# A change to a kernel

A Trainium2 kernel in raw Bass. Each change is traced through the code before it is run; then its result is given, and at the end why.

## The inputs

From the reference program:

~~~python
D_MODEL = 1024
BATCH = 1
SEQ = 256
DEPTH = 1
MIX_WIDTH = D_MODEL
HEAD_DIM = 64
ATTN_WIDTH = MIX_WIDTH // 2
N_Q_HEADS = ATTN_WIDTH // HEAD_DIM
N_KV_HEADS = 2
KV_GROUP = N_Q_HEADS // N_KV_HEADS
KV_WIDTH = N_KV_HEADS * HEAD_DIM
WINDOW = 128
ATTN_BLOCK = 128
LRU_WIDTH = MIX_WIDTH - ATTN_WIDTH
LRU_BLOCKS = 8
LRU_BLOCK_W = LRU_WIDTH // LRU_BLOCKS
CONV_WIDTH = 4
LRU_C = 8.0
IN_SPLITS = [ATTN_WIDTH, ATTN_WIDTH + KV_WIDTH, ATTN_WIDTH + 2 * KV_WIDTH, ATTN_WIDTH + 2 * KV_WIDTH + LRU_WIDTH]
IN_COLS = ATTN_WIDTH + 2 * KV_WIDTH + 2 * LRU_WIDTH
N_EXPERTS = 32
TOP_K = 4
D_EXPERT = D_MODEL
SWIGLU_LIMIT = 7.0
SWIGLU_ALPHA = 1.702
MOE_BLOCK = 256
EPS = 1e-6
DEPTH_2 = 2
GRID_W = 64
ROPE_THETA = 10000.0
Q_BLOCK = 128
MLA_HEADS = 8
MLA_Q_LORA = 256
MLA_KV_LORA = 128
MLA_NOPE = 64
MLA_ROPE = 32
MLA_V = 64
MLA_QK = MLA_NOPE + MLA_ROPE
GQA_HEADS = 8
GQA_KV_HEADS = 2
GQA_HEAD_DIM = 64
POOL_WINDOWS = (2, 4, 8, 16)
POOL_GROUPS = 4
POOL_GROUP = 128
CONV_W = 3
def setup_inputs(seed=0):
    out = dict(first_inputs(seed))
    for name, value in second_inputs(seed + 1).items():
        if name != "x":
            out[name + "_2"] = value
    return out
def setup_inputs(seed=0):
    import zlib
    import numpy as np
    out = dict(_drawn_inputs(seed))
    spreads = {}
    factors = {'b_rg_a': 8.0,
     'b_rg_x': 8.0,
     'sinks': 8.0,
     'b_router': 3.63,
     'b_gu': 6.686,
     'b_down': 8.0,
     'mla_q_norm_g_2': 6.686,
     'mla_q_head_g_2': 7.095,
     'mla_k_head_g_2': 6.75,
     'gqa_q_head_g_2': 8.0,
     'gqa_k_head_g_2': 8.0,
     'ffn_conv_b_2': 5.591}
    for name, (base, spread) in spreads.items():
        noise = np.random.default_rng([zlib.crc32(name.encode()), seed]).standard_normal(out[name].shape)
        drawn = base * np.exp(spread * noise) if base else spread * noise
        out[name] = __import__('jax').numpy.asarray(drawn.astype(out[name].dtype))
    for name, factor in factors.items():
        out[name] = (out[name] * factor).astype(out[name].dtype)
    return out
~~~

## The kernel

This version passes the check below. Parts that the changes do not touch are left out, as marked.

~~~python
from contextlib import ExitStack
import numpy as np
# ... lines 3 to 8 stand in the diff
ACT = mybir.ActivationFunctionType
AX = mybir.AxisListType
P = 128
T = 256
TT = T // P
D = 1024
DT = D // P
EPS = 1e-6
HD = 64
NH = 8
# ... lines 19 to 22 left out
FF = 2816
FT = FF // P
POOLS = (2, 4, 8, 16)
PAD = 8
NEG = -1.0e30
FEW = 64
LIMIT, ALPHA = 7.0, 1.702
# ... lines 30 to 37 stand in the diff
    def at(self, count, run=None):
        return count if run is None else run * self.per + count
class Chain:
    def __init__(self, eng, raised, run=None):
        self.eng, self.raised, self.run, self.n = eng, raised, run, 0
    def mark(self, ins):
        self.n += 1
        ins.then_inc(self.raised.sem, 1)
    def settle(self):
        self.eng.wait_ge(self.raised.sem, self.raised.at(self.n, self.run))
    def step(self, ins):
        self.mark(ins)
        self.settle()
class Fills:
    def __init__(self, order, nbanks, first=0):
        self.order, self.nbanks, self.first = order, nbanks, first
# ... lines 54 to 56 left out
        for _, who in order:
            self.count[who] += 1
            self.drain.append((who, self.count[who]))
    def bank(self, name):
        return self.first + self.index[name] % self.nbanks
    def full(self, name):
        return self.index[name] + 1
    def before(self, name):
        n = self.index[name] - self.nbanks
        return self.drain[n] if n >= 0 else None
class Stream:
    def __init__(self, pieces, words, again=False):
        self.names = [n for n, _ in pieces]
        self.at, self.over = {}, {}
        owners, self.size = [], dict(pieces)
        for run in range(2 if again else 1):
            pos = 0
            for n, (name, w) in enumerate(pieces):
                if pos + w > words:
                    pos = 0
                lo, hi = pos, pos + w
                before = [o for o in owners if o[0] < hi and o[1] > lo]
                rest = [o for o in owners if o not in before]
# ... lines 80 to 85 left out
    def here(self, name):
        return [self.names[i] for i in self.over[name] if i >= 0]
class Arrivals:
# ... lines 89 to 98 left out
    def here(self, name, run=None):
        sig, count = self.where[name]
        return sig.sem, sig.at(count, run)
# ... lines 102 to 140 left out
    at, off = {}, 0
    for k, v in parts.items():
        at[k] = (off, v.shape[1])
# ... lines 144 to 150 left out
    at, off = {}, 0
    for k, n in table.items():
        at[k] = (off, n)
        off += n
    return at, off
def build(nc, dram, out, stop=None):
# ... lines 157 to 160 left out
    CN = dram["consts"].shape[1]
    def sb(name, shape, dt=F32):
        return ctx.enter_context(nc.sbuf_tensor(name, shape, dt))
# ... lines 164 to 177 stand in the diff
            return consts[:, o:o + (n or w)]
        def v1(name, i=None):
            o, w = V1[name]
            return vec1[:, o:o + w] if i is None else vec1[:, o + i:o + i + 1]
        def v2(name, i=None):
            o, w = V2[name]
            return vec2[:, o:o + w] if i is None else vec2[:, o + i:o + i + 1]
        class Carve:
            def __init__(self, spare=False):
                self.areas = [[heap, 0, HEAP]] + ([[ring, LRING, RING]] if spare else [])
            def __call__(self, *shape):
                n = int(np.prod(shape))
                for a in self.areas:
                    if a[1] + n <= a[2]:
                        ap = a[0][:, a[1]:a[1] + n]
                        a[1] += n
                        break
                else:
                    raise ValueError(f"no room for {shape}")
                if len(shape) == 2:
                    return ap.rearrange("p (a b) -> p a b", a=shape[0])
                if len(shape) == 3:
                    return ap.rearrange("p (a b c) -> p a b c", a=shape[0], b=shape[1])
                return ap
# ... lines 202 to 213 left out
        lay_stream = Stream(layer, LRING, again=True)
# ... lines 215 to 218 left out
        def piece(stream, name, a, b=None):
            o = stream.at[name]
            ap = ring[:, o:o + stream.size[name]]
            return ap.rearrange("p (k n) -> p k n", k=a) if b is None else \
                ap.rearrange("p (k g n) -> p k g n", k=a, g=b)
# ... lines 224 to 227 left out
        lay_in = Arrivals([signal(f"lay_in{i}") for i in range(11)],
# ... lines 229 to 231 left out
        take = Carve()
        hT = take(DT, T)
        sq = take(DT, T)
# ... lines 235 to 251 left out
        pT = take(2, 384)
        stat = take(8, 2, NH)
# ... lines 254 to 260 left out
        MIXFILLS = Fills([("ss1", "dve"), ("ad0", "act"), ("at0", "dve"), ("q0", "act"), ("q1", "act"), ("kd", "act"), ("v", "act"),
# ... lines 262 to 267 left out
                         + [(f"mo{i}", "dve") for i in range(4)]
                         + [("ss2", "dve"), ("rt", "dve"), ("rank", "dve"), ("ht0", "act"), ("ht1", "act"),
# ... lines 270 to 276 stand in the diff
        h_ready = signal("h_ready")
        negmax_ready, exp_ready = signal("negmax_ready"), signal("exp_ready")
# ... lines 279 to 292 left out
        take_e.areas[0][1] = 2 * DT * T + 2 * T + 64
# ... lines 294 to 324 left out
        x2_ready = signal("x2_ready")
        fin_full = signal("fin_full")
# ... lines 327 to 345 stand in the diff
        order = [("ss1", "dve"), ("cq", "act"), ("ckv", "act"), ("gq0", "act"), ("gq1", "act"), ("gk", "act"),
                 ("gv", "act"), ("po0", "act"), ("po1", "act"), ("sslat", "dve"), ("ssg0", "dve"), ("ssg1", "dve"),
                 ("ssgk", "dve"), ("ga0", "act"), ("ga1", "act")]
        order += [(f"uq{i}", "act") for i in range(4)] + [(f"uk{i}", "act") for i in range(4)]
        order += [("uv0", "act"), ("uv1", "act")] + [("swg0", "dve"), ("swg1", "dve"), ("swgk", "dve")]
        order += [("pl0", "dve"), ("pl1", "dve"), ("ga2", "act")] + [(f"ssq{i}", "dve") for i in range(4)] + [("ga3", "act"), ("ga4", "act")]
# ... lines 352 to 366 stand in the diff
        LF = Fills(order, 8)
# ... lines 368 to 374 stand in the diff
            "vecs": 1, "sq1": 1, "var1": 1, "std1": 1, "h1": 1, "lsq": 1, "lvar": 1, "lstd": 1, "lat": 1,
# ... lines 376 to 383 stand in the diff
            if w == T:
                return psum[2 * (s % 2) + f].rearrange("p (g w) -> p g w", g=2)
# ... lines 386 to 393 left out
        def _(sp):
            sp.dma_start(xT[:, :, :], dram["xT"].rearrange("(k p) t -> p k t", p=P)).then_inc(small_in.sem, 16)
# ... lines 396 to 405 left out
            for name, _ in mixer:
                if mix_stream.here(name):
                    sp.wait_ge(mix_full.sem, max(MIXFILLS.full(MIX_LAST[m]) for m in mix_stream.here(name)))
                here = mix_in.sem(name)
                if name.startswith("ada"):
                    j = int(name[3:])
                    sp.dma_start(piece(mix_stream, name, 8), w_ada[:, :, 512 * j:512 * (j + 1)]).then_inc(here, 16)
                elif name == "w_q":
                    sp.dma_start(piece(mix_stream, name, 8), w_in[:, :, 0:512]).then_inc(here, 16)
# ... lines 415 to 435 left out
            def load_expert(e, free):
                gu = dram["w_gu"][e].rearrange("(k p) (g n) -> p k g n", p=P, g=2)
                dn = dram["w_down"][e].rearrange("(k p) n -> p k n", p=P)
# ... lines 439 to 448 left out
            def after_mixer(name):
                lo = exp_stream.at[name]
                return mix_full.sem, max(MIXFILLS.full(MIX_LAST[m]) for m, w in mixer
                                         if mix_stream.at[m] < lo + exp_stream.size[name] and mix_stream.at[m] + w > lo)
            def after_expert(e):
                def free(name):
# ... lines 455 to 468 left out
            def load_layer(l, names, before):
# ... lines 470 to 473 left out
                for name in names:
# ... lines 475 to 483 left out
                    here = lay_in.sem(name)
# ... lines 485 to 536 left out
            sp.wait_ge(S["x4"].sem, NL * S["x4"].per)
# ... lines 538 to 540 left out
        def _(pe):
            mm = nc.tensor.matmul
            def product(outp, w, x, nk):
                for k in range(nk):
                    last = mm(outp, w(k), x(k), start=k == 0, stop=k == nk - 1)
                return last
# ... lines 547 to 551 left out
            def halves(bank, parts=P):
                return bank[0:parts, :].rearrange("p (a b) -> p a b", a=2)
# ... lines 554 to 559 left out
            product(b[:, 0:T], lambda k: const("ones"), lambda k: sq[:, k, :], DT).then_inc(mix_full.sem, 1)
# ... lines 561 to 629 left out
                product(b[:, 0:T], lambda k: const("ones"), lambda k: sqm[:, o + k, :], 4).then_inc(mix_full.sem, 1)
# ... lines 631 to 643 left out
            product(b[:, 0:T], lambda k: const("ones"), lambda k: sq[:, k, :], DT).then_inc(mix_full.sem, 1)
# ... lines 645 to 658 left out
            mm(b[0:1, 64:96], const("ones", 1), chosen[:, 1, :], start=False, stop=True).then_inc(mix_full.sem, 1)
# ... lines 660 to 673 left out
            for d in range(DT):
                mm(acc[d], b_down[:, P * d:P * (d + 1)], gateT[0:NE, :], start=d % 2 == 0, stop=False,
                   skip_group_check=True)
# ... lines 677 to 685 left out
            def expert(e, w):
# ... lines 687 to 730 left out
                for j in range(js):
                    for d in range(DT):
# ... lines 733 to 736 left out
                        last = mm(acc[d], y_sb[:, j, P * d:P * (d + 1)], sgT[:, j, :], start=False, stop=True,
                                  skip_group_check=True)
# ... lines 739 to 800 left out
            product(psum[0][:, 0:T], lambda k: const("ones"), lambda k: hT[:, k, :], DT).then_inc(fin_full.sem, 1)
            if stop == "moe":
                return
            with pe.Fori(0, NL) as l:
                def lay(name):
                    return opened(LF, lay_drained, name, l)
                def arrived(name):
                    pe.wait_ge(*lay_in.here(name, l))
                def tiles(name, w, cols, x, nk=DT, parts=P):
                    b = halves(lay(name), parts)
                    for a in range(2):
                        c = cols + parts * a
                        last = product(b[:, a, :], lambda k: w[:, k, c:c + parts], x, nk)
                    last.then_inc(lay_full.sem, 1)
# ... lines 815 to 819 left out
                def done(sig, n=1):
                    pe.wait_ge(S[sig].sem, S[sig].at(n, l))
# ... lines 822 to 824 left out
                def gates(n):
# ... lines 826 to 834 left out
                product(b[:, 0:T], lambda k: const("ones"), lambda k: L["sq"][:, k, :], DT).then_inc(lay_full.sem, 1)
# ... lines 836 to 879 left out
                for t in range(TT):
                    b = lay(f"uv{t}")
                    mm(b[:, :].rearrange("p (a b) -> p a b", a=NH), L["ckv"][:, P * t:P * (t + 1)], w[:, :, HD:P],
                       start=True, stop=True).then_inc(lay_full.sem, 1)
                done("gn")
                for i in range(2):
                    tiles_of(lay(f"swg{i}"), const("swap_g"), L["gq"], 2 * i, P).then_inc(lay_full.sem, 1)
                tiles_of(lay("swgk"), const("swap_g"), L["gk"], 0, P).then_inc(lay_full.sem, 1)
# ... lines 888 to 890 left out
                for i in range(2):
# ... lines 892 to 895 left out
                    last.then_inc(lay_full.sem, 1)
# ... lines 897 to 908 left out
                for i in range(4):
                    tiles_of(lay(f"swq{i}"), const("swap_m")[0:MQ, 0:MQ], L["mq"], 2 * i, MQ).then_inc(lay_full.sem, 1)
                done("kn")
# ... lines 912 to 918 stand in the diff
                        if i == NH:
                            done("rope_m")
                        name = att[i]
# ... lines 922 to 926 left out
                            r = slice(HD * (n % 2), HD * (n % 2) + HD)
                            q, k = L["gq"][r, n // 2, :], L["gk"][r, n // 4, :]
# ... lines 929 to 938 stand in the diff
                                                           pr[:, a, P * st:P * (st + 1)], ident)
# ... lines 940 to 948 stand in the diff
                            for st in range(2):
                                v = L["mv"][:, st, HD * n:HD * (n + 1)] if att[g][0] == "m" else \
                                    L["gv"][:, st, HD * (n // 4):HD * (n // 4 + 1)]
                                last = mm(b[r, 0:T], v, L["pT"][:, g % 4, T * st:T * (st + 1)],
                                          start=st == 0, stop=st == 1)
                        last.then_inc(lay_full.sem, 1)
                pe.wait_ge(lay_drained["dve"].sem, lay_drained["dve"].at(LF.drain[LF.index["pl1"]][1], l))
                drained_act(f"o_{att[2 * NH - 2]}")
# ... lines 957 to 962 left out
                for i in range(4):
                    if i % 2 == 0:
                        arrived(f"wo{i // 2}")
                    tiles(f"wo{i}", piece(lay_stream, f"wo{i // 2}", 8), 2 * P * (i % 2), lambda k: merged2[:, k, :])
# ... lines 967 to 991 stand in the diff
            def out_of(name, dst, src=None, func=ACT.Copy, **kw):
                b = full(name)
                f(dst, b[:, :].rearrange("p (a b) -> p a b", a=2) if src is None else src(b), func, **kw) \
                    .then_inc(mix_drained["act"].sem, 1)
            f(sq[:, :, :], xT[:, :, :], ACT.Square).then_inc(sq_ready.sem, 1)
# ... lines 997 to 1068 left out
            def expert(e, w):
# ... lines 1070 to 1087 left out
            def expert_few(e):
                def gates(s):
# ... lines 1090 to 1117 left out
            f(hT, xT[:, :, :], ACT.Square).then_inc(sq_ready.sem, 1)
            act.wait_ge(var_ready.sem, 3)
            f(rstd[:, 0, :], rstd[:, 0, :], ACT.Sqrt).then_inc(std_ready.sem, 1)
            if stop == "moe":
# ... lines 1122 to 1128 stand in the diff
                def own(name):
                    act.wait_ge(lay_drained["act"].sem, lay_drained["act"].at(LF.drain[LF.index[name]][1], l))
                def out_of(name, dst, src=None, func=ACT.Copy, **kw):
                    b = full(name)
                    f(dst, b[:, :].rearrange("p (a b) -> p a b", a=2) if src is None else src(b), func, **kw) \
                        .then_inc(lay_drained["act"].sem, 1)
                def ready(sig, n=1):
                    act.wait_ge(S[sig].sem, S[sig].at(n, l))
                def two(b):
                    return b.rearrange("p (a b) -> p a b", a=2)
                def gates(n):
# ... lines 1140 to 1142 left out
                f(L["sq"], xT[:, :, :], ACT.Square).then_inc(S["sq1"].sem, 1)
                ready("var1")
                f(L["rs"][:, 0, :], L["rs"][:, 0, :], ACT.Sqrt).then_inc(S["std1"].sem, 1)
# ... lines 1146 to 1148 left out
                f(L["krope"][64:96, :], b[64:96, T:2 * T], ACT.Copy).then_inc(lay_drained["act"].sem, 1)
# ... lines 1150 to 1156 left out
                f(L["rs"][:, 0:2, :], L["rs"][:, 0:2, :], ACT.Sqrt).then_inc(S["lstd"].sem, 1)
                ready("gvar")
                f(L["rs"][:, 2:8, :], L["rs"][:, 2:8, :], ACT.Sqrt).then_inc(S["gstd"].sem, 1)
# ... lines 1160 to 1169 left out
                f(L["sq"][0:MQ], L["mq"][0:MQ], ACT.Square).then_inc(S["qsq"].sem, 1)
# ... lines 1171 to 1174 left out
                f(L["rs"][0:MQ], L["rs"][0:MQ], ACT.Sqrt).then_inc(S["qstd"].sem, 1)
# ... lines 1176 to 1178 left out
                f(L["sq"][0:MQ], L["mk"][0:MQ], ACT.Square).then_inc(S["ksq"].sem, 1)
                gates(3)
                gates(4)
                ready("kvar")
                f(L["rs"][0:MQ], L["rs"][0:MQ], ACT.Sqrt).then_inc(S["kstd"].sem, 1)
# ... lines 1184 to 1212 stand in the diff
                            ready("ffact", ft - 3)
                        for g in range(2):
                            c = g * FT + ft
# ... lines 1216 to 1224 stand in the diff
            dve.wait_ge(small_in.sem, 7 * 16)
            d = Chain(dve, d_chain)
            def full(name):
                dve.wait_ge(mix_full.sem, MIXFILLS.full(name))
                return psum[MIXFILLS.bank(name)]
# ... lines 1230 to 1233 left out
            def variance(name, dst, n, ready):
                taken(v.tensor_scalar(dst, full(name)[:, 0:T], 1.0 / n, EPS, ALU.mult, ALU.add))
                own(name)
                v.reciprocal(dst, dst).then_inc(ready.sem, 1)
# ... lines 1238 to 1285 left out
            for j in range(3):
                for t in range(4):
                    ins = v.scalar_tensor_tensor(out=xc[:, t, :], in0=xr[:, t, j:j + T], scalar=v1("conv_w", 4 * t + j),
# ... lines 1289 to 1333 left out
            for half, (src, g) in enumerate(((attnT, "g_attn"), (lru_a, "g_lru"))):
                for t in range(4):
                    ins = v.scalar_tensor_tensor(out=merged[:, 4 * half + t, :], in0=src[:, t, :], scalar=v1(g, t),
                                                 in1=rstd[:, half, :], op0=ALU.mult, op1=ALU.mult)
                ins.then_inc(merged_ready.sem, 1)
            for i in range(4):
                b = full(f"mo{i}")
                for a in range(2):
                    k = 2 * i + a
                    ins = v.scalar_tensor_tensor(out=xT[:, k, :], in0=b[:, T * a:T * (a + 1)],
# ... lines 1344 to 1373 left out
            for k in range(TOPK):
                for t in range(TT):
                    ins = v.scalar_tensor_tensor(out=chosen[:, t, :], in0=const("experts"), scalar=placef[:, t, k:k + 1],
# ... lines 1377 to 1390 left out
            for k in range(TOPK):
# ... lines 1392 to 1395 left out
                if k:
                    ins = v.tensor_tensor(gate, gate, onehot, ALU.add)
# ... lines 1398 to 1419 left out
            def expert(e, w):
# ... lines 1421 to 1482 left out
            with dve.Fori(0, NL) as l:
                c = Chain(dve, l_dchain, l)
                def full(name):
                    dve.wait_ge(lay_full.sem, lay_full.at(LF.full(name), l))
                    return psum[LF.bank(name)]
# ... lines 1488 to 1493 left out
                def ready(sig, n=1):
                    dve.wait_ge(S[sig].sem, S[sig].at(n, l))
                def two(b):
                    return b.rearrange("p (a b) -> p a b", a=2)
# ... lines 1498 to 1502 left out
                    .then_inc(S["vecs"].sem, 1)
# ... lines 1504 to 1506 left out
                v.reciprocal(L["rs"][:, 0, :], L["rs"][:, 0, :]).then_inc(S["var1"].sem, 1)
                ready("std1")
                for k in range(DT):
                    ins = v.scalar_tensor_tensor(out=L["h"][:, k, :], in0=xT[:, k, :], scalar=v2("attn_norm", k),
# ... lines 1511 to 1513 left out
                c.mark(v.tensor_tensor(L["sq"][:, 0:2, :], L["cq"], L["cq"], ALU.mult))
                v.tensor_tensor(L["sq"][:, 2, :], L["ckv"], L["ckv"], ALU.mult).then_inc(S["lsq"].sem, 1)
                out_act("gk")
                c.mark(v.tensor_tensor(L["sq"][:, 3:7, :], L["gq"], L["gq"], ALU.mult))
# ... lines 1518 to 1523 left out
                v.reciprocal(L["rs"][:, 0:2, :], L["rs"][:, 0:2, :]).then_inc(S["lvar"].sem, 1)
# ... lines 1525 to 1527 left out
                v.reciprocal(L["rs"][:, 2:8, :], L["rs"][:, 2:8, :]).then_inc(S["gvar"].sem, 1)
# ... lines 1529 to 1537 left out
                    taken(v.tensor_tensor(L["rs"][:, 2 * i:2 * i + 2, :], two(full(name)),
                                          sin.unsqueeze(1).to_broadcast([P, 2, T]), ALU.mult))
# ... lines 1540 to 1556 left out
                for q, var, std, norm, buf, gain in (("q", "qvar", "qstd", "qn", "mq", "q_head"),
# ... lines 1558 to 1561 left out
                    v.reciprocal(L["rs"][0:MQ], L["rs"][0:MQ]).then_inc(S[var].sem, 1)
                    ready(std)
                    scaled(L[buf][0:MQ], v2(gain, 0)[0:MQ], L["rs"][0:MQ]).then_inc(S[norm].sem, 1)
                    ready(norm)
                cos, sin = const("cos_m")[0:MQ], const("sin_m")[0:MQ]
                for q, buf, tmp in (("q", "mq", "sq"), ("k", "mk", "rs")):
# ... lines 1568 to 1573 left out
                    ins = v.tensor_tensor(L[buf][0:MQ], L[buf][0:MQ], L[tmp][0:MQ], ALU.add)
# ... lines 1575 to 1577 left out
                        ins.then_inc(S["rope_m"].sem, 1)
                for i in range(2 * NH + 1):
# ... lines 1580 to 1593 stand in the diff
                for i in range(4):
                    o = 4 * (i % 2)
                    acc, tmp = L["sq"][:, o:o + 2, :], L["sq"][:, o + 2:o + 4, :]
                    for br in range(3):
                        taken(v.scalar_tensor_tensor(out=tmp if br else acc, in0=L["gates"][:, 8 * br + 2 * i:8 * br + 2 * i + 2, :],
                                                     scalar=1.0, in1=two(full(f"br{i}{br}")), op0=ALU.add, op1=ALU.mult))
# ... lines 1600 to 1604 left out
                for i in range(4):
                    taken(v.scalar_tensor_tensor(out=xT[:, 2 * i:2 * i + 2, :], in0=two(full(f"wo{i}")), scalar=0.5,
                                                 in1=xT[:, 2 * i:2 * i + 2, :], op0=ALU.mult, op1=ALU.add))
# ... lines 1608 to 1622 stand in the diff
                        for tap in (0, 2):
                            for g in range(2):
                                dst = conv_t[:, 2 * (ft % 4) + g, :]
                                to, src = (slice(1, T), slice(0, T - 1)) if tap == 0 else (slice(0, T - 1), slice(1, T))
                                ins = v.scalar_tensor_tensor(out=dst[:, to], in0=b[:, g, src],
# ... lines 1628 to 1630 left out
                                    taken(ins)
                                else:
# ... lines 1633 to 1648 stand in the diff
                assert c.n == LCH["dve"], ("dve", c.n)
        @block.gpsimd
        def _(pool):
            g = nc.gpsimd
# ... lines 1653 to 1667 stand in the diff
                    bufs = [L["sumA"], L["sumB"]]
                    step = 1
                    while step < w:
# ... lines 1671 to 1674 left out
                        src, step = dst, 2 * step
# ... lines 1676 to 1678 left out
                    ins = g.tensor_tensor(x[:, PAD:PAD + T], dst[:, 0:T], x[:, PAD:PAD + T], ALU.subtract)
# ... lines 1680 to 1687 left out
def kernel(**inputs):
# ... lines 1689 to 1705 left out
    for l in range(NL):
        y = {k: v[l] for k, v in x.items() if k.endswith("_2")}
        two = {
# ... lines 1709 to 1712 left out
            "ffn_norm": tiled(y["ffn_norm_g_2"]), "conv_w": tiled(y["ffn_conv_w_2"].reshape(-1)),
            "conv_b": tiled(y["ffn_conv_b_2"]),
        }
        layers.append(np.concatenate([two[k] for k in VEC2], 1))
# ... lines 1717 to 1729 left out
    for name, a in sent.items():
        arrays[f"in_{name}"] = np.ascontiguousarray(a)
        dram[name] = nc.dram_tensor(f"in_{name}", a.shape, F32, kind="ExternalInput").ap()
# ... lines 1733 to 1736 left out
~~~

## The check

Each version is built for the chip and then run in the instruction-level simulator with its race detector on. The run must end, and the outputs must be finite and agree with the reference within bounds. A version can fail by a data race, a semaphore race, a deadlock, NaN or inf, wrong values, a read of memory that it has not written, or a refusal by the build. The simulator fills memory that was never written with NaN and refuses most reads of bytes that still belong to an earlier tile.

## Change 1, to the kernel above

~~~diff
--- before.py
+++ after.py
@@ -3,6 +3,7 @@
 import concourse.bass as bass
 from concourse import mybir
 F32 = mybir.dt.float32
+F32R = mybir.dt.float32r
 I32 = mybir.dt.int32
 U32 = mybir.dt.uint32
 ALU = mybir.AluOpType
@@ -30,8 +31,11 @@
 RING = 24576
 LRING = 16384
 HEAP = 21600
+UNIT = 2048
+DN_K = UNIT // T
+SPLIT = 2 * DT * T + 4 * UNIT + 2 * FT * T
 STOP = None
-LCH = {"act": 1, "dve": 117, "pool": 17, "expert": 8}
+LCH = {"dve": 117, "pool": 19, "expert": 8}
 class Signal:
     def __init__(self, sem, per=0):
         self.sem, self.per = sem, per
@@ -164,14 +168,18 @@
     def signal(name, per=0):
         return Signal(ctx.enter_context(nc.semaphore(name)), per)
     with ctx:
-        ring = sb("ring", [P, RING])
-        heap = sb("heap", [P, HEAP])
         xT = sb("xT", [P, DT, T])
         consts = sb("consts_sb", [P, CN])
         vec1 = sb("vec1", [P, V1N])
         vec2_all = sb("vec2_all", [P, NL, V2N])
         vec2 = sb("vec2", [P, V2N])
         counts_i = sb("counts_i", [1, NE + 1], I32)
+        with nc.sbuf_tensor("ring", [P, RING], F32) as ring, nc.sbuf_tensor("heap", [P, HEAP], F32) as heap:
+            pass
+        sb("layer_ring", [P, LRING])
+        h_hi, h_lo = sb("h_hi", [P, DT, T], F32R), sb("h_lo", [P, DT, T], F32R)
+        w_hi, w_lo = sb("w_hi", [P, 2, UNIT], F32R), sb("w_lo", [P, 2, UNIT], F32R)
+        f_hi, f_lo = sb("f_hi", [P, FT, T], F32R), sb("f_lo", [P, FT, T], F32R)
         psum = [ctx.enter_context(nc.psum_tensor(f"bank{b}", [P, 512], F32))[:, :] for b in range(8)]
         def const(name, n=None):
             o, w = CAT[name]
@@ -270,7 +278,6 @@
                             ("ht2", "act"), ("ht3", "act"), ("gT", "act")], 8)
         mix_full = signal("mix_full")
         mix_drained = {"act": signal("mix_drained_act"), "dve": signal("mix_drained_dve")}
-        a_chain = signal("mixer_act_chain")
         d_chain = signal("mixer_dve_chain")
         zeroed = signal("zeroed")
         sq_ready, var_ready, std_ready = signal("sq_ready"), signal("var_ready"), signal("std_ready")
@@ -327,19 +334,24 @@
         xin_ready = signal("xin_ready")
         take = Carve(spare=True)
         L = {}
+        tail = Carve()
+        tail.areas[0][1] = HEAP - 3 * DT * T - 64
+        assert tail.areas[0][1] >= SPLIT - (RING - LRING)
+        take.areas[0][2] = tail.areas[0][1]
+        L["sq"], L["rs"], L["mk"] = tail(NH, T), tail(NH, T), tail(NH, T)
+        L["stat"] = tail(3, 8)
         L["h"] = take(DT, T)
         L["cq"], L["ckv"], L["krope"] = take(2, T), take(T), take(T)
         L["gq"], L["gk"], L["gv"] = take(4, T), take(2, T), take(TT, P)
         L["pool"] = take(4, T + 2 * PAD)
         L["sumA"], L["sumB"] = take(T + 2 * PAD), take(T + 2 * PAD)
-        L["sq"], L["rs"] = take(NH, T), take(NH, T)
-        L["mq"], L["mk"], L["mv"] = take(NH, T), take(NH, T), take(TT, 512)
+        L["mq"], L["mv"] = take(NH, T), take(TT, 512)
         L["gates"] = take(24, T)
         L["o"] = take(3, 4, T)
-        L["p"], L["pT"] = take(2, 512), take(4, 512)
-        L["stat"] = take(2, 8)
+        L["p"], L["pT"] = take(3, 512), take(4, 512)
         merged2 = L["mq"]
-        ffact = L["gates"].rearrange("p a b -> p (a b)")[:, 0:FT * T].rearrange("p (a b) -> p a b", a=FT)
+        h_full = L["mk"]
+        ff_t = L["rs"][:, 4:8, :]
         conv_t = L["mk"]
         silu_t = L["sq"]
         heads = [f"m{h}" for h in range(NH)] + [f"g{h}" for h in range(NH)]
@@ -352,15 +364,15 @@
         order += [(f"ssk{i}", "dve") for i in range(4)] + [("ga5", "act"), ("ga6", "act")]
         order += [(f"swq{i}", "dve") for i in range(4)] + [(f"swk{i}", "dve") for i in range(4)] + [("ga7", "act")]
         att = heads[NH:] + heads[:NH]
-        for i in range(2 * NH + 2):
+        for i in range(2 * NH + 3):
             if i < 2 * NH:
                 order.append((f"s_{att[i]}", "act"))
-            if 1 <= i <= 2 * NH:
-                order.append((f"t_{att[i - 1]}", "act"))
+            if 2 <= i < 2 * NH + 2:
+                order.append((f"t_{att[i - 2]}", "act"))
             if i < 4:
                 order.append((f"ga{i + 8}", "act"))
-            if i >= 3 and i % 2:
-                order.append((f"o_{att[i - 3]}", "act"))
+            if i >= 4 and i % 2 == 0:
+                order.append((f"o_{att[i - 4]}", "act"))
         order += [(f"br{i}{b}", "dve") for i in range(4) for b in range(3)]
         order += [(f"wo{i}", "dve") for i in range(4)] + [("ss2", "dve")]
         order += [(f"up{f}", "dve") for f in range(FT)] + [(f"dn{i}", "dve") for i in range(4)]
@@ -368,7 +380,6 @@
         lay_full = signal("lay_full", len(order))
         lay_drained = {"act": signal("lay_drained_act", LF.count["act"]),
                        "dve": signal("lay_drained_dve", LF.count["dve"])}
-        l_achain = signal("layer_act_chain", LCH["act"])
         l_dchain = signal("layer_dve_chain", LCH["dve"])
         l_pchain = signal("layer_pool_chain", LCH["pool"])
         S = {name: signal(f"l_{name}", per) for name, per in {
@@ -376,8 +387,27 @@
             "gsq": 1, "gvar": 1, "gstd": 1, "gn": 1, "rope_g": 1, "qsq": 1, "qvar": 1, "qstd": 1, "qn": 1,
             "ksq": 1, "kvar": 1, "kstd": 1, "kn": 1, "rope_m": 1, "krope": 1, "mixed": 1,
             "nmax": 2 * NH, "pexp": 2 * NH, "pnorm": 2 * NH, "merged": 4, "x3": 1, "sq2": 1, "var2": 1, "std2": 1,
-            "h2": 1, "vals": FT, "conv": FT, "silu": FT, "ffact": FT, "x4": 1}.items()}
-        pads_zero = signal("pads_zero")
+            "h2": 2, "vals": FT, "conv": FT, "silu": FT, "ffact": FT, "x4": 1,
+            "hfull": 2, "hhi": 2, "whi": FT + 12, "wlo": FT + 12, "wused": 8, "fhi": FT, "flo": FT}.items()}
+        def unit(n):
+            if n < FT:
+                src = piece(lay_stream, f"up{n // 2}", 8, 2)[:, :, :, P * (n % 2):P * (n % 2 + 1)]
+                name, src = f"up{n // 2}", src.rearrange("p k g n -> p (k g) n")
+            else:
+                i, c = divmod(n - FT, 3)
+                name = f"down{i}"
+                src = piece(lay_stream, name, FT)[:, DN_K * c:min(DN_K * (c + 1), FT), :]
+            shape = src.shape
+            hi, lo = (x[:, n % 2, 0:shape[1] * shape[2]].rearrange("p (a b) -> p a b", a=shape[1]) for x in (w_hi, w_lo))
+            before = n - 2
+            if before < 0:
+                free = (lay_full, LF.full("wo3"))
+            elif before < FT:
+                free = (lay_full, LF.full(f"up{before}"))
+            else:
+                i, c = divmod(before - FT, 3)
+                free = (lay_full, LF.full(f"dn{i}")) if c == 2 else (S["wused"], 2 * i + c + 1)
+            return name, src, hi, lo, free
         def gu_out(w, s, f):
             if w == FEW:
                 return psum[2 + s % 2][:, 0:4 * w].rearrange("p (g f w) -> p g f w", g=2, f=2)[:, :, f, :]
@@ -912,7 +942,7 @@
                 for i in range(4):
                     tiles_of(lay(f"swk{i}"), const("swap_m")[0:MQ, 0:MQ], L["mk"], 2 * i, MQ).then_inc(lay_full.sem, 1)
                 gates(7)
-                for i in range(2 * NH + 2):
+                for i in range(2 * NH + 3):
                     if i < 2 * NH:
                         if i == 0:
                             done("rope_g")
@@ -929,10 +959,10 @@
                         for a in range(2):
                             last = mm(b[:, a, :], q[:, P * a:P * (a + 1)], k, start=True, stop=True)
                         last.then_inc(lay_full.sem, 1)
-                    if 1 <= i <= 2 * NH:
-                        done("pnorm", i)
-                        b = lay(f"t_{att[i - 1]}")
-                        pr = L["p"][:, (i - 1) % 2, :].rearrange("p (a b) -> p a b", a=2)
+                    if 2 <= i < 2 * NH + 2:
+                        done("pnorm", i - 1)
+                        b = lay(f"t_{att[i - 2]}")
+                        pr = L["p"][:, (i - 2) % 3, :].rearrange("p (a b) -> p a b", a=2)
                         for st in range(2):
                             for a in range(2):
                                 last = nc.tensor.transpose(b[:, T * st + P * a:T * st + P * (a + 1)],
@@ -940,9 +970,9 @@
                         last.then_inc(lay_full.sem, 1)
                     if i < 4:
                         gates(i + 8)
-                    if i >= 3 and i % 2:
-                        b = lay(f"o_{att[i - 3]}")
-                        for g in (i - 3, i - 2):
+                    if i >= 4 and i % 2 == 0:
+                        b = lay(f"o_{att[i - 4]}")
+                        for g in (i - 4, i - 3):
                             drained_act(f"t_{att[g]}")
                             n = int(att[g][1])
                             r = slice(HD * (n % 2), HD * (n % 2) + HD)
@@ -967,25 +997,38 @@
                 done("sq2")
                 b = lay("ss2")
                 product(b[:, 0:T], lambda k: const("ones"), lambda k: L["sq"][:, k, :], DT).then_inc(lay_full.sem, 1)
-                done("h2")
+                done("h2", 2)
                 for f in range(FT):
-                    if f % 2 == 0:
-                        arrived(f"up{f // 2}")
-                    w = piece(lay_stream, f"up{f // 2}", 8, 2)
+                    done("wlo", f + 1)
+                    _, _, hi, lo, _ = unit(f)
                     b = halves(lay(f"up{f}"))
                     for g in range(2):
-                        last = product(b[:, g, :], lambda k: w[:, k, g, P * (f % 2):P * (f % 2 + 1)], h, DT)
+                        for k in range(DT):
+                            wh, wl = hi[:, 2 * k + g, :], lo[:, 2 * k + g, :]
+                            mm(b[:, g, :], wh, h_hi[:, k, :], start=k == 0, stop=False)
+                            mm(b[:, g, :], wh, h_lo[:, k, :], start=False, stop=False)
+                            last = mm(b[:, g, :], wl, h_hi[:, k, :], start=False, stop=k == DT - 1)
                     last.then_inc(lay_full.sem, 1)
                 for i in range(4):
-                    arrived(f"down{i}")
-                    if i == 0:
-                        done("ffact", FT)
-                    tiles(f"dn{i}", piece(lay_stream, f"down{i}", FT), 0, lambda k: ffact[:, k, :], FT)
+                    b = halves(lay(f"dn{i}"))
+                    for c in range(3):
+                        if i == 0:
+                            done("flo", min(DN_K * (c + 1), FT))
+                        done("wlo", FT + 3 * i + c + 1)
+                        _, _, hi, lo, _ = unit(FT + 3 * i + c)
+                        for q in range(hi.shape[1]):
+                            k = DN_K * c + q
+                            for a in range(2):
+                                wh, wl = hi[:, q, P * a:P * (a + 1)], lo[:, q, P * a:P * (a + 1)]
+                                mm(b[:, a, :], wh, f_hi[:, k, :], start=k == 0 and a == 0, stop=False, skip_group_check=True)
+                                mm(b[:, a, :], wh, f_lo[:, k, :], start=False, stop=False, skip_group_check=True)
+                                last = mm(b[:, a, :], wl, f_hi[:, k, :], start=False, stop=k == FT - 1,
+                                          skip_group_check=True)
+                        last.then_inc(S["wused"].sem if c < 2 else lay_full.sem, 1)
         @block.scalar
         def _(act):
             f = nc.scalar.activation
             act.wait_ge(small_in.sem, 7 * 16)
-            a = Chain(act, a_chain)
             def full(name):
                 act.wait_ge(mix_full.sem, MIXFILLS.full(name))
                 return psum[MIXFILLS.bank(name)]
@@ -1122,7 +1165,6 @@
                 return
             act.wait_ge(xin_ready.sem, 8)
             with act.Fori(0, NL) as l:
-                a = Chain(act, l_achain, l)
                 def full(name):
                     act.wait_ge(lay_full.sem, lay_full.at(LF.full(name), l))
                     return psum[LF.bank(name)]
@@ -1184,29 +1226,40 @@
                 gates(5)
                 gates(6)
                 gates(7)
-                for i in range(2 * NH + 2):
+                for i in range(2 * NH + 3):
                     if i < 2 * NH:
                         b = two(full(f"s_{att[i]}"))
                         ready("nmax", i + 1)
                         scale = (MQ if att[i][0] == "m" else HD) ** -0.5
-                        st = L["stat"][:, i % 2, :]
-                        pr = two(L["p"][:, i % 2, :])
+                        st = L["stat"][:, i % 3, :]
+                        pr = two(L["p"][:, i % 3, :])
                         f(pr[:, 0, :], b[:, 0, :], ACT.Exp, scale=scale, bias=st[:, 2:3], accum_out=st[:, 4:5])
                         f(pr[:, 1, :], b[:, 1, :], ACT.Exp, scale=scale, bias=st[:, 3:4], accum_out=st[:, 5:6]) \
                             .then_inc(lay_drained["act"].sem, 1)
-                    if 1 <= i <= 2 * NH:
-                        out_of(f"t_{att[i - 1]}", L["pT"][:, (i - 1) % 4, :], lambda b: b)
+                    if 2 <= i < 2 * NH + 2:
+                        out_of(f"t_{att[i - 2]}", L["pT"][:, (i - 2) % 4, :], lambda b: b)
                     if i < 4:
                         gates(i + 8)
-                    if i >= 3 and i % 2:
-                        n = int(att[i - 3][1])
-                        out_of(f"o_{att[i - 3]}", L["o"][:, 0 if att[i - 3][0] == "m" else 1, n // 2, :],
+                    if i >= 4 and i % 2 == 0:
+                        n = int(att[i - 4][1])
+                        out_of(f"o_{att[i - 4]}", L["o"][:, 0 if att[i - 4][0] == "m" else 1, n // 2, :],
                                lambda b: b[:, 0:T])
                 ready("x3")
                 f(L["sq"], xT[:, :, :], ACT.Square).then_inc(S["sq2"].sem, 1)
+                def leading(n):
+                    name, src, hi, _, free = unit(n)
+                    act.wait_ge(*lay_in.here(name, l))
+                    act.wait_ge(free[0].sem, free[0].at(free[1], l))
+                    f(hi, src, ACT.Copy).then_inc(S["whi"].sem, 1)
+                leading(0)
                 ready("var2")
                 f(L["rs"][:, 0, :], L["rs"][:, 0, :], ACT.Sqrt).then_inc(S["std2"].sem, 1)
-                for ft in range(FT + 1):
+                for i in range(2):
+                    ready("hfull", i + 1)
+                    f(h_hi[:, 4 * i:4 * i + 4, :], h_full[:, 4 * i:4 * i + 4, :], ACT.Copy).then_inc(S["hhi"].sem, 1)
+                for ft in range(FT + 2):
+                    if ft <= FT:
+                        leading(ft + 1)
                     if ft < FT:
                         b = two(full(f"up{ft}"))
                         if ft >= 4:
@@ -1216,9 +1269,14 @@
                             ins = f(conv_t[:, 2 * (ft % 4) + g, :], b[:, g, :], ACT.Identity,
                                     scale=v2("conv_w", 2 * FT + c), bias=v2("conv_b", c))
                         ins.then_inc(S["vals"].sem, 1)
-                    if ft >= 1:
+                    if 1 <= ft <= FT:
                         ready("conv", ft)
                         f(silu_t[:, (ft - 1) % 4, :], conv_t[:, 2 * ((ft - 1) % 4), :], ACT.Silu).then_inc(S["silu"].sem, 1)
+                    if ft >= 2:
+                        ready("ffact", ft - 1)
+                        f(f_hi[:, ft - 2, :], ff_t[:, (ft - 2) % 4, :], ACT.Copy).then_inc(S["fhi"].sem, 1)
+                for n in range(FT + 2, FT + 12):
+                    leading(n)
         @block.vector
         def _(dve):
             v = nc.vector
@@ -1580,14 +1638,14 @@
                     if i < 2 * NH:
                         b = full(f"s_{att[i]}")
                         scale = (MQ if att[i][0] == "m" else HD) ** -0.5
-                        st = L["stat"][:, i % 2, :]
+                        st = L["stat"][:, i % 3, :]
                         c.step(v.tensor_reduce(st[:, 0:2], two(b), AX.X, ALU.max))
                         v.tensor_scalar(st[:, 2:4], st[:, 0:2], -scale, None, ALU.mult).then_inc(S["nmax"].sem, 1)
                     if i >= 1:
                         out_act(f"s_{att[i - 1]}")
-                        st = L["stat"][:, (i - 1) % 2, :]
+                        st = L["stat"][:, (i - 1) % 3, :]
                         c.step(v.reciprocal(st[:, 6:8], st[:, 4:6]))
-                        pr = two(L["p"][:, (i - 1) % 2, :])
+                        pr = two(L["p"][:, (i - 1) % 3, :])
                         v.tensor_tensor(pr, pr, st[:, 6:8].unsqueeze(2).to_broadcast([P, 2, T]), ALU.mult) \
                             .then_inc(S["pnorm"].sem, 1)
                 out_act("ga11")
@@ -1608,15 +1666,27 @@
                 own("wo3")
                 c.mark(v.tensor_copy(L["stat"][:, 0, 0:1], L["stat"][:, 0, 1:2]))
                 v.tensor_copy(L["stat"][:, 1, 0:1], L["stat"][:, 1, 1:2]).then_inc(S["x3"].sem, 1)
+                def rest(n):
+                    _, src, hi, lo, _ = unit(n)
+                    ready("whi", n + 1)
+                    v.tensor_tensor(lo, src, hi.bitcast(F32), ALU.subtract).then_inc(S["wlo"].sem, 1)
+                rest(0)
                 taken(mean(L["rs"][:, 0, :], full("ss2")[:, 0:T], D))
                 own("ss2")
                 v.reciprocal(L["rs"][:, 0, :], L["rs"][:, 0, :]).then_inc(S["var2"].sem, 1)
                 ready("std2")
                 for k in range(DT):
-                    ins = v.scalar_tensor_tensor(out=L["h"][:, k, :], in0=xT[:, k, :], scalar=v2("ffn_norm", k),
+                    ins = v.scalar_tensor_tensor(out=h_full[:, k, :], in0=xT[:, k, :], scalar=v2("ffn_norm", k),
                                                  in1=L["rs"][:, 0, :], op0=ALU.mult, op1=ALU.mult)
-                ins.then_inc(S["h2"].sem, 1)
-                for ft in range(FT + 1):
+                    if k % 4 == 3:
+                        ins.then_inc(S["hfull"].sem, 1)
+                for i in range(2):
+                    ready("hhi", i + 1)
+                    v.tensor_tensor(h_lo[:, 4 * i:4 * i + 4, :], h_full[:, 4 * i:4 * i + 4, :],
+                                    h_hi[:, 4 * i:4 * i + 4, :].bitcast(F32), ALU.subtract).then_inc(S["h2"].sem, 1)
+                for ft in range(FT + 2):
+                    if ft <= FT:
+                        rest(ft + 1)
                     if ft < FT:
                         b = two(full(f"up{ft}"))
                         ready("vals", ft + 1)
@@ -1633,16 +1703,27 @@
                                     c.mark(ins)
                             if tap == 0:
                                 c.settle()
-                    if ft >= 1:
+                    if 1 <= ft <= FT:
                         ready("silu", ft)
-                        v.tensor_tensor(ffact[:, ft - 1, :], silu_t[:, (ft - 1) % 4, :], conv_t[:, 2 * ((ft - 1) % 4) + 1, :],
-                                        ALU.mult).then_inc(S["ffact"].sem, 1)
+                        if ft > 4:
+                            ready("flo", ft - 4)
+                        v.tensor_tensor(ff_t[:, (ft - 1) % 4, :], silu_t[:, (ft - 1) % 4, :],
+                                        conv_t[:, 2 * ((ft - 1) % 4) + 1, :], ALU.mult).then_inc(S["ffact"].sem, 1)
                     if ft < FT:
                         own(f"up{ft}")
                         v.tensor_copy(L["stat"][:, 0, 0:1], L["stat"][:, 0, 1:2]).then_inc(S["conv"].sem, 1)
-                for i in range(4):
+                    if ft >= 2:
+                        ready("fhi", ft - 1)
+                        v.tensor_tensor(f_lo[:, ft - 2, :], ff_t[:, (ft - 2) % 4, :], f_hi[:, ft - 2, :].bitcast(F32),
+                                        ALU.subtract).then_inc(S["flo"].sem, 1)
+                def added(i):
                     taken(v.tensor_tensor(xT[:, 2 * i:2 * i + 2, :], two(full(f"dn{i}")), xT[:, 2 * i:2 * i + 2, :],
                                           ALU.add))
+                for n in range(2, 12):
+                    rest(FT + n)
+                    if n > 2 and n % 3 == 2:
+                        added(n // 3 - 1)
+                added(3)
                 own("dn3")
                 v.tensor_copy(L["stat"][:, 0, 0:1], L["stat"][:, 0, 1:2]).then_inc(S["x4"].sem, 1)
                 ready("x4")
@@ -1653,15 +1734,16 @@
             g.memset(xr[:, :, 0:3], 0.0).then_inc(zeroed.sem, 1)
             if stop:
                 return
-            pool.wait_ge(xin_ready.sem, 8)
-            g.memset(L["pool"][:, :, 0:PAD], 0.0)
-            g.memset(L["pool"][:, :, PAD + T:], 0.0).then_inc(pads_zero.sem, 1)
-            pool.wait_ge(pads_zero.sem, 1)
             with pool.Fori(0, NL) as l:
                 c = Chain(pool, l_pchain, l)
                 def out_act(name):
                     pool.wait_ge(lay_drained["act"].sem, lay_drained["act"].at(LF.drain[LF.index[name]][1], l))
+                pool.wait_ge(S["vecs"].sem, S["vecs"].at(1, l))
+                ones = const("ones", PAD).unsqueeze(1).to_broadcast([P, 4, PAD])
+                for pad in (L["pool"][:, :, 0:PAD], L["pool"][:, :, PAD + T:]):
+                    c.mark(g.tensor_tensor(pad, ones, ones, ALU.subtract))
                 out_act("po1")
+                c.settle()
                 n = T + 2 * PAD
                 for i, w in enumerate(POOLS):
                     x, src = L["pool"][:, i, :], L["pool"][:, i, :]
~~~

### Trace

1. Hunks in order.
   - F32R, UNIT 2048, DN_K 8 and SPLIT are added. LCH loses "act", and pool becomes 19.
   - `ring` and `heap` are allocated last and closed. `layer_ring`, `h_hi/h_lo`, `w_hi/w_lo` and `f_hi/f_lo` are allocated next.
   - The L buffers are carved anew, with `tail` for sq, rs, mk and stat.
   - Fill order: transposes lag by 2 and outputs by 4; p and stat become rings of 3.
   - New counters are hfull, hhi, whi, wlo, wused, fhi and flo; h2 becomes 2. `unit(n)` is new.
   - PE, ACT and DVE run the split fp32r feed-forward. Pool rewrites its pads every layer.

2. Overlay. The sizes in words are layer_ring 16384, h pair 4096, w pair 8192 and f pair 11264. With stack reuse of addresses, h_hi, h_lo and w_hi take ring 16384..24576 exactly. The rest is 15360 words of heap: w_lo 0..4096, f_hi 4096..9728, f_lo 9728..15360. `tail` starts at 21600-6144-64 = 15392, above that. It needs 6144+24 words and fits. The new tensors take 159744 bytes inside the 184704 that were just closed, so the peak does not grow.

3. Carve, with the heap limit at 15392. h ends at 2048, krope at 3072, gv at 4864, pool at 5952, sumB at 6496, mq at 8544 and mv at 9568. gates (6144) would end at 15712, so it goes to ring 16384..22528. o ends at 12640 and p at 14176. pT (2048) would end at 16224, so it goes to ring 22528..24576, which is exactly full. No ValueError arises.

4. Do the split buffers overwrite live attention data? `leading(0)` writes w_hi slot 0 (over gates) after `ready("x3")` and LF.full("wo3"). DVE has consumed gates by x3, and PE has read mq, o, pT and h before wo3 completes. h_hi, h_lo and f_hi come later still. In the next layer, L["h"] is written by DVE, whose previous trip ended with `ready("x4")` after full("dn3"). PE's last f_hi and w_lo reads are therefore finished. ACT's writes to cq, gates and the rest need fills computed from that h.

5. Pool pads lie at heap 4864..5952, inside f_hi. Are they written while PE still reads f_hi? `pool.wait_ge(S["vecs"].sem, S["vecs"].at(1, l))` follows DVE's x4 of the previous trip, so dn3 is complete. In trip 0 DVE reaches vecs after its mixer program; the lines that raise xin_ready are left out. `ones - ones` writes finite zeros, shape [P,4,8] on both sides, all in SBUF, legal for GpSimd. Two marks take 17 to 19, and `c.settle()` precedes the sums. Each core reads only its own partitions.

6. Attention order. PE, ACT and `order` all run s, t, ga, o over 19 trips. At i=0 and 1 there is only s plus gates. At i=4, o_{att[0]} follows t_{att[2]} and needs t of 0 and 1, drained at ACT trips 2 and 3. At i=17, t_{att[15]} is made; at i=18, o_{att[14]} uses it. `done("pnorm", i - 1)` matches DVE trip i-1.

7. Ring of p: the ACT write at i replaces head i-3. ACT trip i-1 waited full(t_{i-3}), so the transpose has read it. stat slot i%3: DVE waited s_{i-3} drained, after Exp read its bias. pT slot (i-2)%4 replaces t_{i-6}. For even i, o_{i-6} was drained by ACT at trip i-2; for odd i, o_{i-7} at trip i-3. This closes.

8. Units. An up unit is 16x128 = 2048 words: strides 512 for k and 256 for g merge. Down units are 8, 8 and 6 rows of 256, at most 2048. whi: 1 + 23 (n=1..23) + 10 (24..33) = 34 = FT+12. wlo is the same. wused: 2 times 4 = 8. fhi and flo: ft 2..23 gives 22. ffact: 22. hfull, hhi and h2: 2 each.

9. Reuse of w slots. n=2 waits up0; n=23 waits up21; n=24 (previous unit 22, i=0 c=0) waits wused 1; n=25 waits wused 2; n=26 waits dn0; n=27 waits wused 3. w_lo is written after whi, hence after the same wait. PE reads only after `done("wlo", n+1)`, which implies whi. Ring pieces are now read by ACT and DVE, yet the PE fill that releases a piece follows wlo. The DMA arrival is waited by ACT, and DVE inherits it through whi.

10. Deadlock? Trip 0: ACT leading(1) needs only wo3; then full up0 needs wlo 1 from rest(0) and h2=2. Trip 10: ACT needs up9, whose wlo 10 came from DVE trip 8, then up10 with wlo 11 from DVE trip 9, then conv 10 and ffact 9 from DVE trip 9. DVE trip 10 needs whi 12, vals 11, silu 10 and fhi 9, all from ACT trip 10, and flo 6 from its own trip 7. ACT trip 10 needs nothing from DVE trip 10. Last: dn0 c=0 needs flo 8 and wlo 23; c=2 needs wlo 25 from n=2. DVE `added(0)` is at n=5, after rest(27), whose whi needs wused 3, raised by PE after dn0 in another bank. No cycle is found.

11. Aliases: h_full and conv_t are both mk. ACT's first conv_t write needs up0, which needs h2=2, so DVE and ACT have read h_full. ff_t is rs 4..7, apart from rs 0. Its slot at ft=5 waits flo 1, and flo 1 implies fhi 1. The silu_t write over sq follows ss2 and up0. Silu slot reuse at ft is covered by `ready("ffact", ft - 3)`.

12. PSUM. In dn, the first matmul of a=0 clears the bank's bits; a=1 starts with its bits clear and overwrites, then accumulates, as the Trainium skill (PSUM page) gives for disjoint columns. In up, g=1's start clears only bits, after g=0 is complete. Each product keeps hi·hi + hi·lo + lo·hi, leaving only lo·lo.

13. Types. Both matmul operands are F32R, written as F32R by the ACT copy or the DVE subtraction. The subtraction reads hi bitcast to F32, the rounded value, so the residual is proper. DVE marks are unchanged, so 117 holds. The "act" key and Chain `a` have no printed user left; unseen lines are not guessed at.

14. Weighing. No fault was met. The riskiest access is the split buffers laid over closed `ring` and `heap`. It is closed by `free = (lay_full, LF.full("wo3"))` on entry and by the x4 and vecs waits into the next layer. What stays open is the builder's treatment of handles used after closing. The forecast is a pass.

Verdict before the run: it passes the check (chance of passing: 77 in 100).

### Result

The version passed the check.

## Why change 1 passed

A near version deadlocked:

~~~text
DeadlockException: Deadlock detected!
simulate(): machine quiescent with 11 timeline(s) still parked — deadlock:
  Core 0: DVE waits for ACT, ACT waits for PE, PE waits for DVE.
  The program has branches, so an instruction said to be still to come may never run.
  Core 0: DVE is stuck at I-7719 (TensorTensor, kernel.py:1679): l_whi (Sem229) is 24 and must be >= 25. ACT I-5212 (Activation, kernel.py:1254) adds 1 on each pass of its loop, and ACT is stuck in that loop at I-5572; 33 more instructions would add to it.
[cut]
~~~

From that version to this one (the hunks that bear on the fault; 11 others are left out):

~~~diff
--- before.py
+++ after.py
@@ -1010,8 +1010,9 @@
                             last = mm(b[:, g, :], wl, h_hi[:, k, :], start=False, stop=k == DT - 1)
                     last.then_inc(lay_full.sem, 1)
-                done("flo", FT)
                 for i in range(4):
                     b = halves(lay(f"dn{i}"))
                     for c in range(3):
+                        if i == 0:
+                            done("flo", min(DN_K * (c + 1), FT))
                         done("wlo", FT + 3 * i + c + 1)
                         _, _, hi, lo, _ = unit(FT + 3 * i + c)
@@ -1254,9 +1253,12 @@
                     f(hi, src, ACT.Copy).then_inc(S["whi"].sem, 1)
                 leading(0)
+                ready("var2")
+                f(L["rs"][:, 0, :], L["rs"][:, 0, :], ACT.Sqrt).then_inc(S["std2"].sem, 1)
                 for i in range(2):
                     ready("hfull", i + 1)
                     f(h_hi[:, 4 * i:4 * i + 4, :], h_full[:, 4 * i:4 * i + 4, :], ACT.Copy).then_inc(S["hhi"].sem, 1)
                 for ft in range(FT + 2):
-                    leading(ft + 1)
+                    if ft <= FT:
+                        leading(ft + 1)
                     if ft < FT:
                         b = two(full(f"up{ft}"))
@@ -1274,5 +1276,5 @@
                         ready("ffact", ft - 1)
                         f(f_hi[:, ft - 2, :], ff_t[:, (ft - 2) % 4, :], ACT.Copy).then_inc(S["fhi"].sem, 1)
-                for n in range(FT + 3, FT + 12):
+                for n in range(FT + 2, FT + 12):
                     leading(n)
         @block.vector
@@ -1684,5 +1686,6 @@
                                     h_hi[:, 4 * i:4 * i + 4, :].bitcast(F32), ALU.subtract).then_inc(S["h2"].sem, 1)
                 for ft in range(FT + 2):
-                    rest(ft + 1)
+                    if ft <= FT:
+                        rest(ft + 1)
                     if ft < FT:
                         b = two(full(f"up{ft}"))
@@ -1717,7 +1720,7 @@
                     taken(v.tensor_tensor(xT[:, 2 * i:2 * i + 2, :], two(full(f"dn{i}")), xT[:, 2 * i:2 * i + 2, :],
                                           ALU.add))
-                for n in range(3, 12):
+                for n in range(2, 12):
                     rest(FT + n)
-                    if n % 3 == 2:
+                    if n > 2 and n % 3 == 2:
                         added(n // 3 - 1)
                 added(3)
~~~

The likeliest break is the hand-over from the `up` units to the `down` units. Unit 24 reuses the slot of unit 22, so ACT's `leading(24)` waits for `wused` 1, which PE raises after the first third of `dn0`.

In the near version DVE stops with `l_whi` at 24 where 25 is needed. Units 0 to 23 are done in the first layer trip, and the missing one is `leading(24)`. There both engines call unit `ft + 1` unguarded, so at ft = 23 `rest(24)` stands before the subtraction that raises `flo` to 22. PE sits at `done("flo", FT)` before any `dn0` matmul. DVE waits for ACT, ACT for PE and PE for DVE, as the message names them.

This version cuts that cycle twice. `if ft <= FT:` moves unit 24 behind the last `fhi` and `flo`, with both tails starting at unit FT + 2. `done("flo", min(DN_K * (c + 1), FT))` asks only `flo` 8 before the part that raises `wused` 1. By the code either cut alone would open this cycle; not run. The rule, that no engine may wait on a chain of waits that needs an instruction standing behind that wait, comes from the code and the message.

On a chip. No chip run of this version is shown, and a pass in the simulator leaves that open.

The trace in hindsight. The forecast was right. Step 10 decided it: "dn0 c=0 needs flo 8 and wlo 23" is correct, since `flo` 8 (DVE trip 9) and unit 22 (trip 21) both come before unit 24, which stands after trip 23. The step stays thin at the deciding place: it never sets `leading(24)` against `wused` 1 and `flo` 22, names no `if ft <= FT:`, and leaves out that c = 2 also needs `flo` 22. Step 9 on ring release and step 5 on `xin_ready` rest on left-out lines, and step 13 leaves the old "act" users unseen. The pass settles, for build and simulator, the tensors declared over the closed `ring` and `heap`.

To carry over. Where a software-pipelined loop prefetches into a two-slot buffer, follow the first prefetch whose free signal comes from the next phase. Check that it stands behind every increment that phase waits for, on each engine, before it raises that free signal.
